# A change to a kernel

A Trainium2 kernel in raw Bass for eight cores. Each change is traced through the code before it is run; then its result is given, and at the end why.

## The inputs

From the reference program:

~~~python
D_MODEL = 1024
BATCH = 8
SEQ = 2048
DEPTH = 1
DEC_BATCH = 128
DEC_SEQ = 1
GLA_HEADS = 4
GLA_DK = 64
GLA_DV = 128
GLA_QK = GLA_HEADS * GLA_DK
GLA_V = GLA_HEADS * GLA_DV
GLA_RANK = 16
GLA_GATE_TEMP = 16.0
SSD_HEADS = 8
SSD_HEADDIM = 64
SSD_INNER = SSD_HEADS * SSD_HEADDIM
SSD_GROUPS = 2
SSD_STATE = 64
CONV_W = 4
SSD_CONV_DIM = SSD_INNER + 2 * SSD_GROUPS * SSD_STATE
CHUNK = 64
EPS = 1e-6
PROJ_SIZES = (GLA_QK, GLA_QK, GLA_V, GLA_V, GLA_RANK, SSD_INNER, SSD_CONV_DIM, SSD_HEADS, D_MODEL, D_MODEL)
IN_DIM = sum(PROJ_SIZES)
def setup_inputs(seed: int = 0) -> dict:
    key = jax.random.key(seed)
    ks = jax.random.split(key, 20)
    f = jnp.float32
    def nrm(k, shape, s):
        return jax.random.normal(k, shape, f) * s
    dt0 = jnp.exp(jax.random.uniform(ks[12], (DEPTH, SSD_HEADS), f, math.log(1e-3), math.log(1e-1)))
    return {
        'x_prompt': nrm(ks[0], (BATCH, SEQ, D_MODEL), 1.0),
        'x_sample': nrm(ks[1], (DEC_BATCH, DEC_SEQ, D_MODEL), 1.0),
        'state_gla': nrm(ks[2], (DEPTH, DEC_BATCH, GLA_HEADS, GLA_DK, GLA_DV), 1.0),
        'state_ssm': nrm(ks[3], (DEPTH, DEC_BATCH, SSD_HEADS, SSD_HEADDIM, SSD_STATE), 0.5),
        'state_conv': nrm(ks[4], (DEPTH, DEC_BATCH, CONV_W - 1, SSD_CONV_DIM), 1.0),
        'norm_g': 1.0 + nrm(ks[5], (DEPTH, D_MODEL), 0.02),
        'w_in': nrm(ks[6], (DEPTH, D_MODEL, IN_DIM), D_MODEL ** -0.5),
        'w_a2': nrm(ks[7], (DEPTH, GLA_RANK, GLA_QK), GLA_RANK ** -0.5),
        'b_a2': nrm(ks[8], (DEPTH, GLA_QK), 0.1),
        'gla_norm_g': 1.0 + nrm(ks[9], (DEPTH, GLA_V), 0.02),
        'conv_w': nrm(ks[10], (DEPTH, CONV_W, SSD_CONV_DIM), CONV_W ** -0.5),
        'conv_b': nrm(ks[11], (DEPTH, SSD_CONV_DIM), 0.01),
        'dt_bias': dt0 + jnp.log(-jnp.expm1(-dt0)),
        'a_log': jnp.log(jax.random.uniform(ks[13], (DEPTH, SSD_HEADS), f, 1.0, 16.0)),
        'd_skip': 1.0 + nrm(ks[14], (DEPTH, SSD_HEADS), 0.1),
        'ssd_norm_g': 1.0 + nrm(ks[15], (DEPTH, SSD_INNER), 0.02),
        'w_br_gla': nrm(ks[16], (DEPTH, GLA_V, D_MODEL), GLA_V ** -0.5),
        'w_br_ssd': nrm(ks[17], (DEPTH, SSD_INNER, D_MODEL), SSD_INNER ** -0.5),
        'w_out': nrm(ks[18], (DEPTH, D_MODEL, D_MODEL), D_MODEL ** -0.5),
        'final_norm_g': 1.0 + nrm(ks[19], (D_MODEL,), 0.02),
    }
~~~

## The kernel

This version passes the check below. Parts that the changes do not touch are left out, as marked.

~~~python
import numpy as np
from contextlib import ExitStack
from itertools import product
import concourse.bass as bass
import concourse.mybir as mybir
from concourse.bass_utils import run_bass_kernel_spmd
F32 = mybir.dt.float32
BF16 = mybir.dt.bfloat16
AF = mybir.ActivationFunctionType
ALU = mybir.AluOpType
AX = mybir.AxisListType
D = 1024
T = 2048
# ... lines 14 to 17 left out
SC = 256
NSC = T // SC
NCH = T // 128
class Sig:
    def __init__(self, sem, keys, step=1):
        self.sem = sem
        self.step = step
        self.count = {k: step * (i + 1) for i, k in enumerate(keys)}
        self.made = 0
    def at(self, *key):
        return self.sem, self.count[key]
    def up(self, *key):
        self.made += self.step
        assert self.count[key] == self.made, (key, self.made)
        return self.sem, self.step
def bc_rows(ap1d, nparts, n, off=0):
    return bass.AP(ap1d.tensor, off, [[0, nparts], [1, n]])
def dap(t, off, pat):
    return bass.AP(t.tensor, off, pat)
def v4(ap, h):
    return ap.rearrange("p (h i) -> p h i", h=h)
SAMPLE_F = {(0, 1): ("qk", "ad"), (0, 2): ("v", "g", "aT"), (0, 3): ("a2", "xc", "buf"), (0, 4): ("z", "u0"), (0, 5): ("u1",),
            (4, 1): ("o",), (7, 1): ("ga0",), (7, 2): ("brg0", "ssum"), (7, 3): ("ga1",), (7, 4): ("brg1",),
            (8, 0): ("gb1",), (8, 1): ("brs1",), (8, 4): ("out0", "out1")}
SAMPLE_T = {(0, 0): ("xnT",), (4, 5): ("ogT",), (7, 6): ("yT",), (8, 3): ("mT",)}
def ring_orders():
    f, c_, t_ = [], [], []
    def conv(s, cc):
        if s < NSC and cc % 2 == 0:
            f.append(("cv", s, cc))
    t_ += [("x", 0), ("x", 1)]
    for cc in range(6):
        conv(0, cc)
# ... lines 51 to 62 stand in the diff
            f += [("out", p - 2, 0, 0), ("out", p - 2, 0, 1)]
        if p == NSC:
            f += [("s", "gb0"), ("s", "brs0")]
        if p + 1 < NSC:
            t_.append(("x", 2 * p + 3))
        if p < NSC:
            c_ += [("cum", 2 * p), ("bcu0", 2 * p), ("bcu1", 2 * p)]
            f += [("kq", p, i) for i in range(4)]
        if 2 <= p:
            f += [("out", p - 2, 1, 0), ("out", p - 2, 1, 1)]
        if p < NSC:
            c_ += [("cum", 2 * p + 1), ("bcu0", 2 * p + 1), ("bcu1", 2 * p + 1)]
        for i in range(8):
            c = 2 * p + i // 4
            if p < NSC:
                if i % 4 == 0:
                    c_ += [("bx", c), ("sc", c), ("a", c, "c")]
                    t_.append(("kb", c))
                    if i:
                        t_.append(("yg", c - 1))
                    f += [("v", c), ("g", c)]
                elif i % 4 == 1:
                    c_ += [("o", c), ("kv", c)]
                    f.append(("z", c))
                elif i % 4 == 2:
                    c_ += [("y", c), ("h", c)]
                else:
                    t_.append(("og", c))
            if 1 <= p <= NSC:
                f += [("gate", p - 1, i), ("br", p - 1, i)]
# ... lines 93 to 95 left out
            t_ += [("s", n) for n in SAMPLE_T.get((p, i), ())]
    return f, c_, t_
RING_F, RING_C, RING_T = ring_orders()
def build_program():
# ... lines 100 to 120 left out
    with ExitStack() as st:
        def sb(name, shape, dt):
            return st.enter_context(nc.sbuf_tensor(name, shape, dt))
# ... lines 124 to 143 left out
        pt = st.enter_context(nc.psum_tensor("pt", [128, 1024], BF16))
# ... lines 145 to 186 left out
        yg = sb("yg", [128, 512], BF16)
        sqj = sb("sqj", [128, 512], BF16)
        ogT = sb("ogT", [128, 2, 4, SC], BF16)
# ... lines 190 to 192 left out
        diffs = [v4(yx[:, :], 4), tg[:, :, :].rearrange("p a (b c) -> p (a b) c", c=128)]
# ... lines 194 to 198 left out
        SS, CC, TT, two = range(NSC), range(NCH), range(NCH), range(2)
# ... lines 200 to 214 left out
        d_xt = [sig("d_xt%d" % i, range(i, NCH, 2), step=16) for i in two]
        xsq = sig("xsq", TT)
        rstd1 = sig("rstd1", keys=[(t, n) for t in range(4) for n in ("ln", "exp")])
        rstd3 = sig("rstd3", keys=[(t, n) for t in range(4, NCH) for n in ("mean", "pow")])
# ... lines 219 to 250 left out
        ogt = sig("ogt", CC); ogc = sig("ogc", CC); ygt = sig("ygt", CC); ygc = sig("ygc", CC)
        d_xr = [sig("d_xr%d" % i, SS, step=16) for i in two]
        gam = sig("gam", SS, range(8)); brm = sig("brm", SS, range(8))
# ... lines 254 to 262 left out
        p_pe = sig("p_pe", keys=[(n,) for n in ["xnT", "qk", "ad", "v", "g", "aT", "a2", "xc", "buf", "z", "u0", "u1", "xcA", "xcB", "o", "ogT",
# ... lines 264 to 270 left out
        p_dve = sig("p_dve", keys=[("xnT",), ("a",), ("dt",), ("a2",), ("buf",)] + [("cv", w, cc) for w in range(4) for cc in range(6)] + [("dA",)]
                    + [k for j in range(8) for k in [("Gu", j)] + [("Gr", j, r) for r in range(4)]]
                    + [("xdt",), ("Hu", 0), ("Hr", 0), ("Hu", 1), ("Hr", 1), ("og",), ("Hu", 2), ("Hr", 2), ("ogT",)]
# ... lines 274 to 280 left out
        e_vgz = {n: sig("e_" + n, range(1), step=16) for n in ("v", "g", "z", "u", "dt", "dA", "ba", "a", "buf")}
# ... lines 282 to 304 left out
        for c in CC:
# ... lines 306 to 319 left out
            freed[("og", c)] = ogc.at(c)
            freed[("yg", c)] = ygc.at(c)
        for n in ("qk", "v", "g", "z", "u0", "u1", "aT", "xcA", "xcB", "o"):
            freed[("s", n)] = p_act.at(n)
        for n in ("xnT", "a2", "buf", "ogT", "ssum", "mT", "out0", "out1"):
# ... lines 325 to 333 left out
        bank_of, before = {}, {}
        for order, ring in ((RING_F, banks[0:3]), (RING_C, banks[3:7]), (RING_T, [pt])):
# ... lines 336 to 354 left out
        ogT_f = ogT[:, 1, :, :].rearrange("p a b -> p (a b)").bitcast(F32)
# ... lines 356 to 373 left out
        cst1 = ogT[0:3, 0, :, :].rearrange("p a b -> p (a b)").bitcast(F32)
# ... lines 375 to 384 left out
        def tensor_program(e):
# ... lines 386 to 401 left out
            def proj_tok(out, c, c0, n):
                if c == 0:
                    weight(c0, c0 + n)
                sl = slice((c % 2) * 128, (c % 2) * 128 + 128)
                for kc in range(8):
                    i = mm(out, xnT[c // 2 % 3][:, kc, sl], w_in_bf[:, kc, c0:c0 + n], kc == 0, kc == 7)
# ... lines 408 to 414 left out
            def conv_proj(s, c0):
                b = v4(take("cv", s, c0)[:, :], 2)
# ... lines 417 to 429 left out
            def cumulate(c):
# ... lines 431 to 434 left out
                for g in range(2):
                    b = v4(take("bcu%d" % g, c)[:, :], 4)
# ... lines 437 to 449 left out
            def sample(p, i):
# ... lines 451 to 470 left out
                elif (p, i) == (0, 3):
# ... lines 472 to 480 left out
                    e.wait_ge(*e_vgz["buf"].at(0))
# ... lines 482 to 495 left out
                elif (p, i) == (4, 5):
                    b = take("s", "ogT")
                    e.wait_ge(*p_dve.at("og"))
                    e.transpose(b[:, 0:64], ogs[0:64, :], ident_bf[0:64, 0:64]).then_inc(*p_pe.up("ogT"))
                elif p == 7 and i in (1, 3):
                    s_proj("ga%d" % (i // 2), C_GA + i // 2 * 512, 512)
                elif p == 7 and i in (2, 4):
                    e.wait_ge(*p_dve.at("ogT"))
# ... lines 504 to 510 left out
                    b = take("s", "yT")
                    e.wait_ge(*p_dve.at("yn1"))
                    e.transpose(b[:, 0:128], ynd[:, :], ident_bf[:, :]).then_inc(*p_pe.up("yT"))
                elif (p, i) == (8, 0):
                    s_proj("gb1", C_GB + 512, 512)
                elif (p, i) == (8, 1):
                    s_branch("brs1", ynT3, wbrs, 1)
                elif (p, i) == (8, 3):
                    b = take("s", "mT")[:, 0:8 * NS].rearrange("p (kc t) -> p kc t", kc=8)
                    e.wait_ge(*p_pool.at("mrg1"))
                    for kc in range(8):
                        ins = e.transpose(b[:, kc, :], xm[:, kc * 128:(kc + 1) * 128], ident_bf[0:NS, 0:NS])
                    ins.then_inc(*p_pe.up("mT"))
                elif (p, i) == (8, 4):
                    e.wait_ge(*p_dve.at("mT"))
                    for half in range(2):
                        b = take("s", "out%d" % half)
                        for kc in range(8):
                            ins = mm(b[0:NS, :], mTs[:, kc, :], wout[:, kc, half * 512:(half + 1) * 512], kc == 0, kc == 7)
                        ins.then_inc(*p_pe.up("out%d" % half))
            def ssd_transpose(c):
                b = take("yg", c)
                e.wait_ge(*ygd.at(c))
                for cc in range(4):
                    i = e.transpose(b[:, cc * 128:(cc + 1) * 128], yg[:, cc * 128:(cc + 1) * 128], ident_bf[:])
                i.then_inc(*ygt.up(c))
            def x_phase(p):
                if p < NSC:
                    proj(take("a", p)[0:16, 0:SC], p, C_A, 16).then_inc(*amm_.up(p))
                    bdt = take("dt", p)[:, 0:16].rearrange("p (t h) -> p t h", t=2)
# ... lines 541 to 546 stand in the diff
                    for cc in range(4):
                        i = e.transpose(b[0:NS, cc * 128:(cc + 1) * 128], xcT[:, cc, :], ident_f[:, :])
                    i.then_inc(*p_pe.up("xcA"))
                    b = take("s", "xcB")
                    for cc in (4, 5):
                        i = e.transpose(b[0:NS, (cc - 4) * 128:(cc - 3) * 128], xcT[:, cc, :], ident_f[:, :])
                    i.then_inc(*p_pe.up("xcB"))
                if p + 1 < NSC:
                    norm_transpose(2 * p + 2)
                if p < NSC:
                    if p == 0:
                        e.wait_ge(*d_wa2.at(0))
                    bv = v4(take("w2", p)[:, :], 2)
                    e.wait_ge(*alrc.at(p))
                    for cc in range(2):
                        i = mm(bv[:, cc, :], wa2[:, cc * 128:(cc + 1) * 128], alr[:, :], True, True)
# ... lines 563 to 570 stand in the diff
                    s_branch("brs0", ynT3, wbrs, 0)
                if p + 1 < NSC:
                    norm_transpose(2 * p + 3)
                if p < NSC:
                    cumulate(2 * p)
                    for i in range(4):
                        b = take("kq", p, i)
                        proj(b[:, 0:SC], p, (C_K, C_Q)[i // 2] + (i % 2) * 128, 128).then_inc(*kqm.up(p, i))
                if 2 <= p:
                    out_proj(p - 2, 1)
                if p < NSC:
                    cumulate(2 * p + 1)
            def recur_a(c):
                s, sl = c // 2, slice((c % 2) * 128, (c % 2) * 128 + 128)
                b = take("bx", c)
                e.wait_ge(*csil.at(s, 6))
                for cc in range(4):
                    i = e.transpose(b[:, cc * 128:(cc + 1) * 128], xsT[s % 2][:, cc, sl], ident_f[:])
                i.then_inc(*bxt.up(c))
                b = take("sc", c)[:, 0:256].rearrange("p (g i) -> p g i", g=2)
                mm(b, BT[s % 2][:, sl], Cpad[s % 2][:, :, sl], True, True).then_inc(*scmm.up(c))
                proj_tok(take("v", c)[:, :], c, C_V, 512).then_inc(*vmm.up(c))
                b = v4(take("a", c, "c")[:, :], 4)
                e.wait_ge(*kqd.at(s, 3))
                for cc in range(2):
                    i = mm(b[:, 2 * cc:2 * cc + 2, :], ktT[:, cc, sl], qpad[:, 2 * cc:2 * cc + 2, sl], True, True)
                i.then_inc(*amm.up(c))
                b = take("kb", c)
                for cc in range(2):
                    e.transpose(b[:, cc * 128:(cc + 1) * 128], ktT[:, cc, sl], ident_bf[:])
                e.transpose(b[:, 256:384], BT[s % 2][:, sl], ident_bf[:]).then_inc(*kbt.up(c))
                proj_tok(take("g", c)[:, :], c, C_G, 512).then_inc(*gmm.up(c))
            def recur_o(c):
                sl = slice((c % 2) * 128, (c % 2) * 128 + 128)
                b = v4(take("o", c)[:, :], 4)
# ... lines 606 to 609 left out
                for h in range(4):
                    mm(b[:, h, :], ATm[:, h, :], vtok[:, h * 128:(h + 1) * 128], True, False)
                    i = mm(b[:, h, :], qpad[:, h, sl], S_bf[:, h // 2, :], False, True)
# ... lines 613 to 636 left out
            def gate_and_branch(s, m):
                ms = slice(m * 128, (m + 1) * 128)
                b = v4(take("gate", s, m)[:, :], 2)
# ... lines 640 to 642 left out
                b = v4(take("br", s, m)[:, :], 2)
                if m == 0:
                    if s == 0:
                        e.wait_ge(*fold.at("s", 3))
                    e.wait_ge(*ogc.at(2 * s + 1))
                    e.wait_ge(*ygc.at(2 * s + 1))
                for i, (w, src) in enumerate(((wbrg, ogT), (wbrs, ygT))):
                    for cc in range(4):
                        ins = mm(b[:, i, :], w[:, cc, ms], src[:, s % 2, cc, :], cc == 0, cc == 3)
                ins.then_inc(*brm.up(s, m))
            def y_phase(p):
                for i in range(8):
# ... lines 655 to 664 left out
                    if p < NSC and i % 4 == 3:
# ... lines 666 to 669 left out
                        ins.then_inc(*ogt.up(c))
                    if i in (0, 2, 4) and p + 1 < NSC:
                        conv_proj(p + 1, i)
                    if p < NSC and i == 4:
                        ssd_transpose(c - 1)
# ... lines 675 to 690 left out
            e.wait_ge(*hup.at(NCH - 1, "add"))
# ... lines 692 to 699 left out
                i = mm(banks[5][0:4, (cc - 4) * 128:(cc - 3) * 128], xbc_raw[:, cc, 0:4], ident_f[:], True, True)
            i.then_inc(*stt_pe.up("c1"))
            x_phase(NSC)
            y_phase(NSC)
            x_phase(NSC + 1)
        def scalar_program(e):
            def act(out, in_, func, **kw):
                return e.activation(out=out, in_=in_, func=func, **kw)
            def copy(out, in_):
                return e.activation(out=out, in_=in_, func=AF.Identity)
            def norm_square(t):
                e.wait_ge(*d_xt[t % 2].at(t))
                if t > 1:
                    e.wait_ge(*xtr.at(t - 2))
                for k in pieces(t // 2 - 2):
                    if t % 2 == 0 and k[1] % 3 == 1:
                        e.wait_ge(*s_st[1].at(*k))
                        e.wait_ge(*piece_read(k))
                if t % 2 and t > 1:
                    e.wait_ge(*csil.at(t // 2 - 1, 6))
                act(xnb[t % 2][:, :], xb[t % 2][:], AF.Square, accum_out=ss[:, t % 2:t % 2 + 1]).then_inc(*xsq.up(t))
            def norm_scale(t):
                e.wait_ge(*(rstd1.at(t, "exp") if t < 4 else rstd3.at(t, "pow")))
                act(xnb[t % 2][:, :], xb[t % 2][:], AF.Identity, scale=sm[:, t % 2:t % 2 + 1]).then_inc(*xns.up(t))
            def normalise(t):
                r = sm[:, t % 2:t % 2 + 1]
                norm_square(t)
                e.wait_ge(*xsq.at(t))
                act(r, ss[:, t % 2:t % 2 + 1], AF.Ln, scale=1.0 / D, bias=EPS).then_inc(*rstd1.up(t, "ln"))
# ... lines 729 to 734 stand in the diff
            def conv_copy(s, c0):
                e.wait_ge(*cvm.at(s, c0))
                if s and c0 == 0:
                    e.wait_ge(*carry.at(s - 1))
                copy(xbc_raw[:, c0:c0 + 2, 3:SC + 3], v4(bank_of[("cv", s, c0)][:, :], 2)).then_inc(*xbcc.up(s, c0))
            def conv_base(s, c0):
                if c0:
                    e.wait_ge(*csil.at(s, c0 - 1))
                else:
                    if s:
                        e.wait_ge(*csil.at(s - 1, 6))
                    e.wait_ge(*xtr.at(2 * s + 1))
                for cc in (c0, c0 + 1):
                    act(cacc[cc % 2][:, :], v4(bank_of[("cv", s, c0)][:, :], 2)[:, cc % 2, :], AF.Identity, scale=cw(3, cc), bias=cb[:, cc:cc + 1]).then_inc(*cvb.up(s, cc))
            def conv_silu(s, cc):
                pb = s % 2
                e.wait_ge(*conv.at(s, cc, 2))
                if cc < 4:
                    act(xsT[pb][:, cc, :], cacc[cc % 2][:, :], AF.Silu).then_inc(*csil.up(s, cc))
                elif cc == 4:
                    act(BT[pb][:, :], cacc[0][:, :], AF.Silu).then_inc(*csil.up(s, 4))
                else:
                    for g in range(2):
                        pr = slice(64 * g, 64 * g + 64)
                        act(Cpad[pb][pr, g, :], cacc[1][pr, :], AF.Silu).then_inc(*csil.up(s, 5 + g))
            def decays(c):
                for g in range(2):
                    pr = slice(64 * g, 64 * g + 64)
                    bv = v4(bank_of[("bcu%d" % g, c)][:, :], 4)
                    e.wait_ge(*dif.at(c, g))
                    if c > 1 and g == 0:
                        e.wait_ge(*ymm.at(c - 2))
                    act(decay[:, c % 2, 4 * g:4 * g + 4, :], diffs[g], AF.Exp).then_inc(*dec.up(c, g))
                    if c > 1 and g == 0:
                        e.wait_ge(*hup.at(c - 2, "mul"))
                    act(ecum[c % 2][pr, :, :], bv[pr, :, :], AF.Exp).then_inc(*ecu.up(c, g))
            def final_square(s, ti):
                e.wait_ge(*res.at(s, ti, 1))
                if s:
                    e.wait_ge(*rstd2.at(s - 1, ti, "mean"))
                act(mrgT[:, :, ti * 128:(ti + 1) * 128], xb[ti][:].rearrange("p (a b) -> p a b", a=8), AF.Square,
                    accum_out=ss[:, 14 + ti:15 + ti]).then_inc(*fsq.up(s, ti))
            def x_phase(p):
# ... lines 778 to 783 stand in the diff
                    e.wait_ge(*e_vgz["g"].at(0))
                    e.wait_ge(*e_vgz["z"].at(0))
                    s_copy(xcs[:, 0:512], "xcA")
                    s_copy(xcs[:, 512:768], "xcB")
                if p < NSC:
                    e.wait_ge(*dtr.at(p))
                    act(dtt[:, :, :], dtt[:, :, :], AF.Exp).then_inc(*dtx.up(p, "e"))
                    if p == 1:
                        e.wait_ge(*p_dve.at("dt"))
                        act(sm[0:NS, 24:32], sm[0:NS, 24:32], AF.Exp).then_inc(*p_act.up("dte"))
                    bv = v4(bank_of[("w2", p)][:, :], 2)
                    e.wait_ge(*w2m.at(p))
                    if p:
                        e.wait_ge(*kqd.at(p - 1, 3))
                        e.wait_ge(*eblc.at(p - 1))
                    else:
                        e.wait_ge(*k_prm.at("nba2"))
                    if p == 1:
                        e.wait_ge(*e_vgz["u"].at(0))
                    for k in pieces(p - 1):
                        if k[1] % 3 % 2 == 0:
                            e.wait_ge(*s_st[0].at(*k))
                            e.wait_ge(*piece_read(k))
                    for cc in range(2):
                        act(eb[:, cc, :], bv[:, cc, :], AF.Exp, scale=-1.0, bias=nba2[:, cc:cc + 1]).then_inc(*ebx.up(p, "e%d" % cc))
                    if p == 1:
                        e.wait_ge(*p_dve.at("a2"))
                        act(a_s, a_s, AF.Exp, scale=-1.0).then_inc(*p_act.up("ae"))
                    e.wait_ge(*dtx.at(p, "e"))
                    act(dtt[:, :, :], dtt[:, :, :], AF.Ln, bias=1.0).then_inc(*dtx.up(p, "ln"))
                    if p == 1:
                        e.wait_ge(*p_act.at("dte"))
                        act(sm[0:NS, 24:32], sm[0:NS, 24:32], AF.Ln, bias=1.0).then_inc(*p_act.up("dtl"))
                    e.wait_ge(*ebx.at(p, "e1"))
                    act(eb[:, :, :], eb[:, :, :], AF.Ln, bias=1.0).then_inc(*ebx.up(p, "ln"))
# ... lines 819 to 826 stand in the diff
                    e.wait_ge(*ebe.at(p))
                    act(enb[:, :, :], bpos[:, :, :], AF.Exp, scale=1.0 / 16).then_inc(*enbe.up(p))
                    if p == 1:
                        e.wait_ge(*p_dve.at("dA"))
                        act(sm[0:NS, 32:40], sm[0:NS, 32:40], AF.Exp).then_inc(*p_act.up("dA"))
                        e.wait_ge(*p_act.at("al"))
                        act(a_s, a_s, AF.Exp, scale=-1.0 / 16).then_inc(*p_act.up("aa"))
                    decays(2 * p)
                if 2 <= p:
                    final_square(p - 2, 0)
                if p < NSC:
                    decays(2 * p + 1)
                if p == NSC:
                    s_tanh(gbS[0], "gb0", "thb0")
                if 2 <= p:
                    final_square(p - 2, 1)
                if p == 0:
                    e.wait_ge(*e_x.at(0))
                    act(xn_s, x_s, AF.Square, accum_out=ss[0:NS, 2:3]).then_inc(*p_act.up("sqx"))
                    e.wait_ge(*p_act.at("sqx"))
                    act(sm[0:NS, 2:3], ss[0:NS, 2:3], AF.Ln, scale=1.0 / D, bias=EPS).then_inc(*p_act.up("lnx"))
                    e.wait_ge(*p_act.at("lnx"))
                    act(sm[0:NS, 2:3], sm[0:NS, 2:3], AF.Exp, scale=-0.5).then_inc(*p_act.up("rx"))
                    e.wait_ge(*p_act.at("rx"))
                    act(xn_s, x_s, AF.Identity, scale=sm[0:NS, 2:3]).then_inc(*p_act.up("xn"))
            def s_copy(dst, name):
                e.wait_ge(*p_pe.at(name))
                copy(dst, bank_of[("s", name)][0:NS, 0:dst.shape[1]]).then_inc(*p_act.up(name))
            def s_tanh(dst, name, key):
                e.wait_ge(*p_pe.at(name))
                act(dst, bank_of[("s", name)][0:NS, :], AF.Tanh, scale=0.5).then_inc(*p_act.up(key))
            def sample(p, i):
# ... lines 859 to 864 left out
                elif (p, i) == (0, 2):
# ... lines 866 to 868 left out
                    copy(alr[0:16, 0:NS], bank_of[("s", "aT")][0:16, 0:NS]).then_inc(*p_act.up("aT"))
                elif (p, i) == (0, 3):
                    e.wait_ge(*p_pe.at("xc"))
                    copy(xcT, bank_of[("s", "xc")][:, 0:6 * NS].rearrange("p (c s) -> p c s", c=6)).then_inc(*p_act.up("xcp"))
# ... lines 873 to 900 left out
                elif (p, i) == (8, 0):
                    e.wait_ge(*ogd.at(NCH - 1))
                    e.wait_ge(*yzd.at(NCH - 1))
# ... lines 904 to 907 left out
            def gate_tanh(p, i):
# ... lines 909 to 913 left out
                act(tg[:, :, :], v4(bank_of[("gate", p - 1, i)][:, :], 2), AF.Tanh, scale=0.5).then_inc(*gth.up(p - 1, i))
            def y_phase(p):
                for i in range(8):
                    c = 2 * p + i // 4
                    sl = slice((c % 2) * 128, (c % 2) * 128 + 128)
                    chunk, gates = p < NSC, 1 <= p <= NSC
                    if chunk and i % 4 == 0:
                        e.wait_ge(*kbt.at(c))
                        if c:
                            e.wait_ge(*kvm.at(c - 1))
                        copy(kpad_diag, pt[:, 0:256].rearrange("p (c h d) -> p c h d", c=2, h=2)).then_inc(*kcp.up(c))
                        if c:
                            e.wait_ge(*hmm.at(c - 1))
                        copy(Bpad_diag, pt[:, 256:384].rearrange("p (g n) -> p g n", g=2)).then_inc(*bcp.up(c))
                        e.wait_ge(*vmm.at(c))
                        copy(vtok[:, :], bank_of[("v", c)][:, :]).then_inc(*vcp.up(c))
                        e.wait_ge(*gmm.at(c))
                        if c:
                            e.wait_ge(*ogd.at(c - 1))
                        act(gt[:, :], bank_of[("g", c)][:, :], AF.Silu).then_inc(*gsil.up(c))
                    if chunk and i % 4 == 1:
                        b = bank_of[("o", c)]
                        e.wait_ge(*omm.at(c))
                        if c:
                            e.wait_ge(*orst.at(c - 1, "mean"))
                        for h in range(4):
                            ins = act(sqj[:, h * 128:(h + 1) * 128], b[:, h * 128:(h + 1) * 128], AF.Square, accum_out=ss[:, 8 + h:9 + h])
                        ins.then_inc(*osq.up(c))
                        e.wait_ge(*zmm.at(c))
                        if c:
                            e.wait_ge(*yzd.at(c - 1))
                        act(zt[:, :], bank_of[("z", c)][:, :], AF.Silu).then_inc(*zsil.up(c))
# ... lines 946 to 951 stand in the diff
                        norm_scale(2 * p + 4)
                    if i in (0, 2, 4) and p + 1 < NSC:
                        conv_copy(p + 1, i)
                        conv_base(p + 1, i)
                    if chunk and i == 4:
                        ssd_copy(c - 1)
                    if chunk and i % 4 == 1:
                        e.wait_ge(*sup.at(c, "mul"))
                        copy(S_bf[:, :, :], S_f[:, :, :]).then_inc(*scp.up(c))
                    if chunk and i % 4 == 2:
                        e.wait_ge(*yzd.at(c))
                        if c:
                            e.wait_ge(*yrst.at(c - 1, "mean"))
                        for g in range(2):
                            ins = act(sqj[:, g * 256:(g + 1) * 256], yx[:, g * 256:(g + 1) * 256], AF.Square, accum_out=ss[:, 12 + g:13 + g])
                        ins.then_inc(*ysq.up(c))
# ... lines 968 to 980 stand in the diff
            e.wait_ge(*k_rep.at("A"))
            act(A_rep[:], A_rep[:], AF.Exp).then_inc(*k_expA.up(0))
            e.wait_ge(*k_zero.at("Bpad"))
            e.wait_ge(*k_prm.at("prm"))
            normalise(2)
            for c0 in (0, 2, 4):
                conv_copy(0, c0)
                if c0:
                    conv_silu(0, c0 - 2)
                    conv_silu(0, c0 - 1)
                conv_base(0, c0)
            conv_silu(0, 4)
            conv_silu(0, 5)
            normalise(3)
            for p in range(NSC):
                x_phase(p)
                y_phase(p)
            x_phase(NSC)
            y_phase(NSC)
            x_phase(NSC + 1)
        def vector_program(e):
            def tt(out, in0, in1, op):
                return e.tensor_tensor(out=out, in0=in0, in1=in1, op=op)
            def ts(out, in0, s1, s2, op0, op1=None):
                if op1 is None:
                    return e.tensor_scalar(out=out, in0=in0, scalar1=s1, scalar2=None, op0=op0)
                return e.tensor_scalar(out=out, in0=in0, scalar1=s1, scalar2=s2, op0=op0, op1=op1)
            def stt(out, in0, scalar, in1, op0, op1):
                return e.scalar_tensor_tensor(out=out, in0=in0, scalar=scalar, in1=in1, op0=op0, op1=op1)
            def norm_evacuate(t):
# ... lines 1011 to 1014 left out
                tt(xnT[s % 3][:, :, (t % 2) * 128:(t % 2) * 128 + 128], pt[:, :].rearrange("p (kc t) -> p kc t", kc=8),
# ... lines 1016 to 1033 left out
            def final_scale(s, ti):
                e.wait_ge(*rstd2.at(s, ti, "pow"))
                if s == 0 and ti == 0:
                    e.wait_ge(*d_fng.at(0))
                stt(xb[ti][:], xb[ti][:], sm[:, 40 + ti:41 + ti], fng_rep[:], ALU.mult, ALU.mult).then_inc(*fin.up(s, ti))
            def differences(c):
# ... lines 1040 to 1046 left out
                for g in range(2):
                    bv = v4(bank_of[("bcu%d" % g, c)][:, :], 4)
                    e.wait_ge(*bcu.at(c, g))
                    if g and c == 2:
                        e.wait_ge(*e_vgz["v"].at(0))
# ... lines 1052 to 1058 left out
            def x_phase(p):
# ... lines 1060 to 1065 left out
                if p < NSC:
# ... lines 1067 to 1074 left out
                    for cc in range(2):
                        for ci in range(2):
                            sl = slice(ci * 128, (ci + 1) * 128)
                            i = e.tensor_tensor_scan(out=bpos[:, cc, sl], data0=ones_f[:, :], data1=eb[:, cc, sl], initial=0.0,
                                                     op0=ALU.mult, op1=ALU.add)
                    i.then_inc(*scan.up(p))
                if 2 <= p:
                    residual(p - 2, 0)
                if p + 1 < NSC:
                    norm_evacuate(2 * p + 3)
                if p < NSC:
                    differences(2 * p)
                    e.wait_ge(*enbe.at(p))
                    for cc in range(2):
                        e.wait_ge(*kqm.at(p, cc))
                        tt(ktT[:, cc, :], bank_of[("kq", p, cc)][:, 0:SC], enb[:, cc, :], ALU.mult).then_inc(*kqd.up(p, cc))
                    for cc in range(2):
                        e.wait_ge(*kqm.at(p, 2 + cc))
                        for hh in range(2):
                            pr = slice(64 * hh, 64 * hh + 64)
                            i = stt(qpad[pr, 2 * cc + hh, :], bank_of[("kq", p, 2 + cc)][pr, 0:SC], 0.125, eb[pr, cc, :], ALU.mult, ALU.mult)
                        i.then_inc(*kqd.up(p, 2 + cc))
                if 2 <= p:
                    residual(p - 2, 1)
                if p < NSC:
                    differences(2 * p + 1)
                if p == NSC + 1:
                    e.wait_ge(*p_pool.at("fr"))
                    stt(xs2, xs2, sm[0:NS, 2:3], fng_rep[0:NS, :], ALU.mult, ALU.mult).then_inc(*p_dve.up("fin"))
                if p == NSC:
# ... lines 1105 to 1111 stand in the diff
            def s_gate(key, gate, tanh, name):
                e.wait_ge(*p_act.at(tanh))
                e.wait_ge(*p_pe.at(name))
                stt(gate, gate, 1.0, bank_of[("s", name)][0:NS, :], ALU.add, ALU.mult).then_inc(*p_dve.up(key))
            def update_gla(k):
                j, S = k[1], piece[k[1] % 3 % 2]
                e.wait_ge(*s_ld[j % 3 % 2].at(*k))
                e.wait_ge(*p_pool.at("kv", j))
                for r in range(4):
                    rs = slice(r * 128, (r + 1) * 128)
                    i = stt(S[:, rs], S[:, rs], a1[:, 4 * j + r:4 * j + r + 1], prod[:, rs], ALU.mult, ALU.add)
                i.then_inc(*p_dve.up("Gu", j))
            def accumulate_gla(k):
                j, S = k[1], piece[k[1] % 3 % 2]
                e.wait_ge(*p_dve.at("Gu", j))
                for r in range(4):
                    rs, q = slice(r * 128, (r + 1) * 128), q1[:, 4 * j + r:4 * j + r + 1]
                    if (j, r) == (0, 0):
                        ts(pacc, S[:, rs], q, None, ALU.mult).then_inc(*p_dve.up("Gr", 0, 0))
                    else:
                        e.wait_ge(*(p_dve.at("Gr", j, r - 1) if r else p_dve.at("Gr", j - 1, 3)))
                        stt(pacc, S[:, rs], q, pacc, ALU.mult, ALU.add).then_inc(*p_dve.up("Gr", j, r))
            def update_ssd(k):
                j, H = k[1], piece[k[1] % 3 % 2]
                e.wait_ge(*s_ld[j % 3 % 2].at(*k))
                e.wait_ge(*p_pool.at("xB", j))
                stt(H, H, dtA2[:, 1:2], prod, ALU.mult, ALU.add).then_inc(*p_dve.up("Hu", j))
            def reduce_ssd(k):
                j = k[1]
                e.wait_ge(*p_pool.at("HC", j))
                e.tensor_reduce(out=y2s[:, j * 8:j * 8 + 8], in_=prod.rearrange("p (q n) -> p q n", q=8), axis=AX.X, op=ALU.add).then_inc(*p_dve.up("Hr", j))
            def sample(p, i):
# ... lines 1144 to 1154 left out
                if (p, i) == (0, 0):
                    e.wait_ge(*p_pe.at("xnT"))
                    tt(xnTs, pt[:, 0:8 * NS].rearrange("p (kc t) -> p kc t", kc=8), ng.unsqueeze(2).broadcast_to([128, 8, NS]), ALU.mult).then_inc(*p_dve.up("xnT"))
# ... lines 1158 to 1162 left out
                elif (p, i) == (0, 3):
                    e.wait_ge(*p_pe.at("a2"))
                    e.wait_ge(*e_vgz["ba"].at(0))
# ... lines 1166 to 1185 left out
                elif (p, i) == (4, 6):
                    e.wait_ge(*p_pe.at("ogT"))
                    e.tensor_copy(out=ogTs, in_=pt[:, 0:64].rearrange("p (s h) -> p h s", h=4)).then_inc(*p_dve.up("ogT"))
# ... lines 1189 to 1211 left out
                elif (p, i) == (7, 7):
                    e.wait_ge(*p_pe.at("yT"))
                    for j in range(2):
                        pr = slice(64 * j, 64 * j + 64)
                        e.tensor_copy(out=ynT3[pr, :, :].rearrange("p (g h) s -> p g h s", g=2),
                                      in_=pt[pr, 0:128].rearrange("p (h j s g) -> p j g h s", h=2, j=2, g=2)[:, j]).then_inc(*p_dve.up("yT%d" % j))
                elif (p, i) == (8, 1):
                    s_gate("gb1", gbS[1], "thb1", "brs1")
                elif (p, i) == (8, 3):
                    e.wait_ge(*p_pe.at("mT"))
                    e.tensor_copy(out=mTs, in_=pt[:, 0:8 * NS].rearrange("p (kc t) -> p kc t", kc=8)).then_inc(*p_dve.up("mT"))
# ... lines 1223 to 1228 left out
            def gate_mul(p, i):
                e.wait_ge(*gth.at(p - 1, i))
                e.wait_ge(*brm.at(p - 1, i))
                stt(tg[:, :, :], tg[:, :, :], 1.0, v4(bank_of[("br", p - 1, i)][:, :], 2), ALU.add, ALU.mult).then_inc(*gmul.up(p - 1, i))
            def y_phase(p):
                for i in range(8):
                    c = 2 * p + i // 4
                    if p < NSC:
                        s, ci = p, c % 2
                        sl = slice(ci * 128, (ci + 1) * 128)
                        dc = decay[:, ci, :, :]
                        if i % 4 == 0:
# ... lines 1241 to 1254 left out
                            tt(ATm[:, :, :], v4(bank_of[("a", c, "c")][:, :], 4),
                               mask_bf[:, :].unsqueeze(1).broadcast_to([128, 4, 128]), ALU.mult).then_inc(*amd.up(c))
                            e.wait_ge(*ecu.at(c, 1))
                            for g in range(2):
                                pr = slice(64 * g, 64 * g + 64)
                                ins = tt(CsT[pr, :, :], ecum[ci][pr, :, :], Cpad[s % 2][pr, g, sl].unsqueeze(1).broadcast_to([64, 4, 128]), ALU.mult)
# ... lines 1261 to 1279 left out
                        elif i % 4 == 2:
                            b = bank_of[("o", c)]
                            e.wait_ge(*orst.at(c, "pow"))
                            e.wait_ge(*gsil.at(c))
                            if c:
                                e.wait_ge(*ogt.at(c - 1))
                            for h in range(4):
                                hs = slice(h * 128, (h + 1) * 128)
                                ins = stt(og[:, hs], b[:, hs], sm[:, 8 + h:9 + h], gt[:, hs], ALU.mult, ALU.mult)
                            ins.then_inc(*ogd.up(c))
                            e.wait_ge(*ymm.at(c))
                            e.wait_ge(*xdd.at(c, 1))
                            tt(yx[:, :], bank_of[("y", c)][:, :], yx[:, :], ALU.add).then_inc(*yxd.up(c))
                            if c:
                                e.wait_ge(*hcp.at(c - 1))
                                e.wait_ge(*hup.at(c - 1, "add"))
                            tt(hT_f[:, :, :], hT_f[:, :, :], ecum[ci][:, :, 127:128].broadcast_to([128, 4, 64]), ALU.mult).then_inc(*hup.up(c, "mul"))
                            e.wait_ge(*yxd.at(c))
                            e.wait_ge(*zsil.at(c))
                            tt(yx[:, :], yx[:, :], zt[:, :], ALU.mult).then_inc(*yzd.up(c))
                            e.wait_ge(*hup.at(c, "mul"))
                            e.wait_ge(*hmm.at(c))
                            tt(hT_f[:, :, :], hT_f[:, :, :], bank_of[("h", c)][:, 0:256].rearrange("p (h q) -> p h q", h=4), ALU.add).then_inc(*hup.up(c, "add"))
                        else:
                            e.wait_ge(*yrst.at(c, "pow"))
                            e.wait_ge(*yzd.at(c))
                            if c:
                                e.wait_ge(*ygt.at(c - 1))
                            for g in range(2):
                                gsl = slice(g * 256, (g + 1) * 256)
                                ins = ts(yg[:, gsl], yx[:, gsl], sm[:, 12 + g:13 + g], None, ALU.mult)
# ... lines 1311 to 1316 stand in the diff
            for n, t in (("S_f", S_f), ("S_bf", S_bf), ("hT_f", hT_f), ("hpad", hpad), ("xbc", xbc_raw), ("qpad", qpad),
                         ("C0", Cpad[0]), ("C1", Cpad[1]), ("kpad", kpad), ("Bpad", Bpad)):
                e.memset(t[:], 0.0).then_inc(*k_zero.up(n))
            e.wait_ge(*k_prmT.at(0))
            e.tensor_copy(out=prm[:], in_=banks[6][:, 0:48]).then_inc(*k_prm.up("prm"))
            e.wait_ge(*k_prm.at("prm"))
            ts(nba2[:], prm[:, 8:10], -1.0, None, ALU.mult).then_inc(*k_prm.up("nba2"))
            e.wait_ge(*k_prm.at("nba2"))
            e.wait_ge(*k_zero.at("Bpad"))
            e.wait_ge(*k_pool.at("ident_bf"))
            norm_evacuate(0)
            norm_evacuate(1)
            for c0 in (0, 2, 4):
                convolve(0, c0)
            e.wait_ge(*k_expA.at(0))
            ts(A_rep[:], A_rep[:], -1.0, None, ALU.mult).then_inc(*k_prm.up("A"))
            e.wait_ge(*k_prm.at("A"))
            for p in range(NSC):
                x_phase(p)
                y_phase(p)
            e.wait_ge(*stt_pe.at("h"))
            e.wait_ge(*ygd.at(NCH - 1))
            e.tensor_copy(out=hout.rearrange("p (g hh) n -> p hh g n", g=2),
                          in_=banks[3][0:64, :].rearrange("p (hh g n) -> p hh g n", hh=4, g=2)).then_inc(*stt_dve.up("h"))
            e.wait_ge(*stt_pe.at("c0"))
            e.tensor_copy(out=cst1, in_=banks[4][0:3, :]).then_inc(*stt_dve.up("c0"))
            e.wait_ge(*stt_pe.at("c1"))
            e.tensor_copy(out=cst2, in_=banks[5][0:3, 0:256]).then_inc(*stt_dve.up("c1"))
            x_phase(NSC)
            y_phase(NSC)
# ... lines 1347 to 1490 left out
        def sync_program(e):
# ... lines 1492 to 1497 left out
            def load_residual(s, ti):
                t = 2 * s + ti
                if t + 6 < NCH:
# ... lines 1501 to 1540 left out
            e.dma_start(out=buf_s, in_=sconv.rearrange("s r c -> (s r) c")).then_inc(*e_vgz["buf"].up(0))
            e.dma_start(out=ba2r, in_=bc_rows(b_a2, NS, 256)).then_inc(*e_vgz["ba"].up(0))
# ... lines 1543 to 1549 left out
            e.dma_start(out=d_v, in_=v_s).then_inc(*e_vgz["v"].up(0))
            e.wait_ge(*p_act.at("g"))
            e.dma_start(out=d_g, in_=g_s).then_inc(*e_vgz["g"].up(0))
            e.wait_ge(*p_act.at("z"))
            e.dma_start(out=d_z, in_=z_s).then_inc(*e_vgz["z"].up(0))
            e.wait_ge(*p_act.at("u1"))
            e.dma_start(out=convs[:, 2, :], in_=u_s).then_inc(*e_vgz["u"].up(0))
# ... lines 1557 to 1562 left out
            e.dma_start(out=d_dt, in_=sm[0:NS, 24:32]).then_inc(*e_vgz["dt"].up(0))
            load_x(7)
            e.wait_ge(*p_act.at("dA"))
            e.dma_start(out=d_dA, in_=sm[0:NS, 32:40]).then_inc(*e_vgz["dA"].up(0))
            e.wait_ge(*p_act.at("aa"))
            e.dma_start(out=d_a, in_=a_s).then_inc(*e_vgz["a"].up(0))
            e.wait_ge(*e_qk.at(0))
            e.wait_ge(*e_vgz["v"].at(0))
            e.wait_ge(*e_vgz["g"].at(0))
# ... lines 1572 to 1575 left out
            e.wait_ge(*e_vgz["a"].at(0))
            e.dma_start(out=split(a1, 2), in_=dap(d_a, 0, [[32, 2], [64, 64], [1, 32]])).then_inc(e_q1.sem, 16)
            for p in range(1, NSC + 2):
                s, ps = p - 2, pieces(p)
                if p == NSC:
                    e.wait_ge(*sup.at(NCH - 1, "mul"))
# ... lines 1582 to 1587 left out
                if p == NSC:
                    e.wait_ge(*bxt.at(NCH - 1))
# ... lines 1590 to 1612 left out
                if p == 3:
                    e.wait_ge(*p_dve.at("Gr", 7, 3))
                    for n in ("z", "dt", "dA"):
                        e.wait_ge(*e_vgz[n].at(0))
# ... lines 1617 to 1628 left out
            e.wait_ge(*e_vgz["u"].at(0))
# ... lines 1630 to 1652 left out
def _in_maps(inputs):
# ... lines 1654 to 1662 left out
    for c in range(8):
# ... lines 1664 to 1669 left out
        maps.append(m)
# ... lines 1671 to 1687 left out
~~~

## The check

Each version is built for the chip and then run in the instruction-level simulator with its race detector on. The run must end, and the outputs must be finite and agree with the reference within bounds. A version can fail by a data race, a semaphore race, a deadlock, NaN or inf, wrong values, a read of memory that it has not written, or a refusal by the build. The simulator fills memory that was never written with NaN and refuses most reads of bytes that still belong to an earlier tile.

## Change 1, to the kernel above

~~~diff
--- before.py
+++ after.py
@@ -51,12 +51,12 @@
     for p in range(NSC + 2):
         if p < NSC:
             f += [("a", p), ("dt", p)]
+        if 1 <= p <= NSC:
+            t_.append(("yg", 2 * p - 1))
         if p == 1:
             f += [("s", "xcA"), ("s", "xcB")]
         if p + 1 < NSC:
             t_.append(("x", 2 * p + 2))
-        if 1 <= p <= NSC:
-            t_.append(("yg", 2 * p - 1))
         if p < NSC:
             f.append(("w2", p))
         if 2 <= p:
@@ -541,6 +541,8 @@
                     for ti in range(2):
                         i = proj_tok(bdt[:, ti, :], 2 * p + ti, C_DT, 8)
                     i.then_inc(*dtm.up(p))
+                if 1 <= p <= NSC:
+                    ssd_transpose(2 * p - 1)
                 if p == 1:
                     e.wait_ge(*p_act.at("xc"))
                     b = take("s", "xcA")
@@ -563,8 +565,6 @@
                     i.then_inc(*w2m.up(p))
                 if 2 <= p:
                     out_proj(p - 2, 0)
-                if 1 <= p <= NSC:
-                    ssd_transpose(2 * p - 1)
                 if p == NSC:
                     s_proj("gb0", C_GB, 512)
                     e.wait_ge(*p_dve.at("yT1"))
@@ -729,6 +729,13 @@
                 e.wait_ge(*rstd1.at(t, "ln"))
                 act(r, r, AF.Exp, scale=-0.5).then_inc(*rstd1.up(t, "exp"))
                 norm_scale(t)
+            def og_copy(c):
+                e.wait_ge(*ogt.at(c))
+                if c > 3 and c % 2 == 0:
+                    e.wait_ge(*brm.at(c // 2 - 2, 7))
+                if c == 2:
+                    e.wait_ge(*e_vgz["a"].at(0))
+                copy(ogT[:, c // 2 % 2, :, (c % 2) * 128:(c % 2) * 128 + 128], v4(pt[:, 0:512], 4)).then_inc(*ogc.up(c))
             def ssd_copy(c):
                 e.wait_ge(*ygt.at(c))
                 copy(ygT[:, c // 2 % 2, :, (c % 2) * 128:(c % 2) * 128 + 128], v4(pt[:, 0:512], 4)).then_inc(*ygc.up(c))
@@ -778,6 +785,8 @@
                 if p < NSC:
                     e.wait_ge(*amm_.at(p))
                     copy(alr[:, :], bank_of[("a", p)][0:16, 0:SC]).then_inc(*alrc.up(p))
+                if 1 <= p <= NSC:
+                    ssd_copy(2 * p - 1)
                 if 1 <= p and p + 1 < NSC:
                     norm_scale(2 * p + 3)
                 if p == 1:
@@ -819,8 +828,6 @@
                     if p == 1:
                         e.wait_ge(*p_act.at("ae"))
                         act(a_s, a_s, AF.Ln, bias=1.0).then_inc(*p_act.up("al"))
-                if 1 <= p <= NSC:
-                    ssd_copy(2 * p - 1)
                 if p < NSC:
                     e.wait_ge(*scan.at(p))
                     act(eb[:, :, :], bpos[:, :, :], AF.Exp, scale=-1.0 / 16).then_inc(*ebe.up(p))
@@ -946,6 +953,8 @@
                     if i in (2, 4, 6) and p + 1 < NSC:
                         conv_silu(p + 1, i - 2)
                         conv_silu(p + 1, i - 1)
+                    if chunk and i == 7 and c < NCH - 1:
+                        og_copy(c)
                     if gates:
                         gate_tanh(p, i)
                     if i == 6 and p + 2 < NSC:
@@ -968,13 +977,8 @@
                         e.wait_ge(*hup.at(c, "add"))
                         copy(hpad[0:64, :, 0:64], hT_f[0:64, :, :])
                         copy(hpad[64:128, :, 64:128], hT_f[64:128, :, :]).then_inc(*hcp.up(c))
-                    if chunk and i % 4 == 3:
-                        e.wait_ge(*ogt.at(c))
-                        if p > 1 and c % 2 == 0:
-                            e.wait_ge(*brm.at(p - 2, 7))
-                        if c == 2:
-                            e.wait_ge(*e_vgz["a"].at(0))
-                        copy(ogT[:, p % 2, :, sl], v4(pt[:, 0:512], 4)).then_inc(*ogc.up(c))
+                    if chunk and (i == 3 or c == NCH - 1 and i == 7):
+                        og_copy(c)
                     sample(p, i)
             normalise(0)
             normalise(1)
@@ -1105,7 +1109,8 @@
                     s_gate("gb0", gbS[0], "thb0", "brs0")
                 if 2 <= p:
                     final_scale(p - 2, 0)
-                    final_scale(p - 2, 1)
+                    if p > NSC:
+                        final_scale(p - 2, 1)
                 if p == 4:
                     e.wait_ge(*e_x2.at(0))
                     ts(xdt2, x2, dtA2[:, 0:1], None, ALU.mult).then_inc(*p_dve.up("xdt"))
@@ -1311,6 +1316,8 @@
                             ins.then_inc(*ygd.up(c))
                     if 1 <= p <= NSC:
                         gate_mul(p, i)
+                    if i == 0 and 2 <= p:
+                        final_scale(p - 2, 1)
                     if i in (1, 3, 5) and p + 1 < NSC:
                         convolve(p + 1, i - 1)
                     sample(p, i)
~~~

### Trace

1. Hunks in diff order.
 - Ring table: `("yg", 2p-1)` moves ahead of `("x", 2p+2)` in RING_T, which has the single PSUM tile `pt`.
 - PE `x_phase`: `ssd_transpose(2p-1)` moves ahead of the xcA/xcB work and `norm_transpose(2p+2)`; its old place is deleted.
 - ScalarE: new helper `og_copy(c)`, touching `pt`, `ogT`, and semaphores ogt, brm, `e_vgz["a"]`, ogc.
 - ScalarE `x_phase`: `ssd_copy(2p-1)` moves ahead of `norm_scale(2p+3)`; old place deleted.
 - ScalarE `y_phase`: at i=7 with c<15, `og_copy` precedes `gate_tanh`; at i=3, and at c=15, it stays late.
 - VectorE: `final_scale(p-2, 1)` moves from `x_phase(p)` to `y_phase(p)`, i=0, after `gate_mul`; p=9 keeps the old place. It touches `xb[1]`, `sm[:,41]`, `fin`.

2. Does the `take` order match the ring? For p=1 the table gives yg 1, x 4, x 5. PE calls `ssd_transpose(1)`, then `norm_transpose(4)`, then `norm_transpose(5)`. For p=7 it is yg 13 only, since p+1<8 fails. For p=8 it is yg 15. For p=0 there is no yg, then x 2, x 3. Each matches, and RING_F is untouched.

3. What does each neighbour in `pt` now wait for? yg(2p-1) follows og(2p-1), freed by `ogc.at(c)`, which ScalarE makes at the end of `y_phase(p-1)`. x(2p+2) follows yg(2p-1), freed by `ygc.at`. x(2p+3) follows x(2p+2), freed by the VectorE evacuation. The bank still has one user at a time, so neither a PE write against a ScalarE read nor a second reader arises.

4. Can the early `ssd_copy(2p-1)` block ScalarE in a cycle? It waits `ygt.at(c)`. PE reaches that transpose after the a and dt projections of p, whose banks were last those of br 6 and gate 7 of the previous phase, unless a hidden line adds an item. Those are freed by gmul and gth of `y_phase(p-1)`. PE also waits `ygd`, made by VectorE at i=7 of the same phase from `yrst` and `yzd`. ScalarE has already issued ysq at i=6. Nothing in this chain needs ScalarE's later `norm_scale(2p+3)`. The amm_ wait of `alr` comes first on PE as well. No cycle.

5. Does `norm_transpose(2p+2)` then starve? Its input xns(2p+2) comes from `norm_scale(2 * p + 4)` at i=6 of the earlier phase, so it needs only ygc, which ScalarE gives early. The transpose of 2p+3 needs `norm_scale(2p+3)`, which follows `ssd_copy` on ScalarE. That is ordered forwards too.

6. Does `ssd_copy` lose a guard by moving? For c=2p-1 it writes `ygT` slot (p-1)%2, columns 128 to 255. The readers of that slot's old contents are the branch matmuls of s=p-3, all done at brm(p-3,7). ScalarE waits `brm.at(c // 2 - 2, 7)` in `og_copy(2p-2)`, at i=3 of `y_phase(p-1)`: for c=12, brm(4,7). That precedes this copy in ScalarE's own queue.
 The move also puts it before the p=1 waits on g, z and u. Could staging data alias slot 0 of `ygT`? The lines defining `g_s`, `z_s` and `u_s` are left out. However, `ssd_copy(0)` writes every cc row of slot 0, columns 0 to 127, during `y_phase(0)` with no such wait, so a whole-slot view there would already be overwritten. Slot 1 is first written by c=2, after those waits. The printed lines show no lost guard.

7. Does the new `og_copy` keep the old indices? `c // 2 % 2` equals p%2, since c is 2p or 2p+1. The old condition `p > 1 and c % 2 == 0` equals c>3 and even. c=2 keeps the wait on a. Operand shapes are unchanged: 4 by 128 bf16 from `pt` into `ogT` in SBUF, by ScalarE, which reads PSUM legally. Each c from 0 to 15 is copied exactly once: even c at i=3, odd c to 13 early at i=7, and 15 late. `ogc.up(c)` therefore counts in order, as its assert demands.

8. Can the early copy at i=7 deadlock against `gate_tanh(p,7)`? ScalarE now waits ogt(c) before issuing tanh 7. PE may place gate and branch 7 before the og transposes. Over three banks, gate 7 takes br 5's bank, freed by gmul(p-1,5), and br 7 takes gate 6's bank, freed by gth(p-1,6). Both come from i below 7, so PE does not need tanh 7. The transposes need ogd(c), made by VectorE at i=6 before gate_mul 6.
 The `pt` predecessor remains to be tested. At p=4, ogT is freed by VectorE sample (4,6), after gate_mul(4,6) whose tanh ScalarE issued at i=6; fine. At p=7, yT is freed by sample (7,7), which follows gate_mul(7,7) and hence tanh(7,7). An early copy there would close a cycle. c is 15 there, `c < NCH - 1` is false, and the copy runs after `gate_tanh`. That exception cuts the cycle.

9. Is `final_scale(s,1)` late for anything? VectorE order for p=2: residual(0,0), residual(0,1), final_scale(0,0), then in `y_phase(2)` gate_mul(2,0) and final_scale(0,1). fin still counts (0,0), (0,1), (1,0). At p=8 it is (6,1) in `y_phase(8)`, then p=9 gives (7,0), (7,1). All pairs are covered.
 Can the sync store of `xb[1]` and the next load hold something that VectorE needs before this point? The next x into `xb[1]` is t=2p+5. `norm_square` of odd t waits csil(t//2-1,6) = csil(p+1,6), issued at i=6, so ScalarE cannot need it by i=0. Piece loads feed `update_gla` and `update_ssd` in `sample`, which comes after i=0's final_scale. The sync order is partly left out, but printed consumers lie later.

10. Are `xb[1]` and `sm[:,41]` still intact then? The next residual into `xb[1]` loads after this output is stored, with fin as its order. The next mean into column 41 follows fsq(s+1,1), which follows residual(s+1,1) on VectorE in `x_phase(p+1)`, after this scale. ScalarE's square of `xb[1]` only reads and precedes rstd2. The wait on `rstd2.at(s, ti, "pow")` moves with the function, so the Trainium skill's warning about a same-engine read of fresh data without a wait does not apply.

11. Weighing: no count, slot or bank disagrees. The riskiest new access is the i=7 `og_copy` ahead of tanh, closed by the `c < NCH - 1` exception and by gth 6 freeing br 7's bank. The remaining doubt is in the left-out sync, pool and alias lines. The forecast is a pass.

Verdict before the run: it passes the check (chance of passing: 83 in 100).

### Result

The version passed the check. It also gave the right result on a Trainium2 chip.

## Why change 1 passed

A near version deadlocked:

~~~text
DeadlockException: Deadlock detected!
simulate(): machine quiescent with 5 timeline(s) still parked — deadlock:
  Core 0: DVE waits for ACT, ACT waits for PE, PE waits for DVE.
  Core 0: DVE is stuck at I-8648 (EventSemaphore, just before kernel.py:1013): gth (Sem203) is 55 and must be >= 56. ACT I-6537 (Activation, kernel.py:707) would add 1, but comes 4 instructions after I-6533, where ACT is stuck; 8 more instructions would add to it.
  Core 0: ACT is stuck at I-6533 (EventSemaphore, just before kernel.py:709): ogt (Sem195) is 15 and must be >= 16. PE I-4761 (Matmult, kernel.py:669) would add 1, but comes 5 instructions after I-4756, where PE is stuck.
[cut]
~~~

From that version to this one:

~~~diff
--- before.py
+++ after.py
@@ -954,5 +954,5 @@
                         conv_silu(p + 1, i - 2)
                         conv_silu(p + 1, i - 1)
-                    if chunk and i == 7:
+                    if chunk and i == 7 and c < NCH - 1:
                         og_copy(c)
                     if gates:
@@ -978,5 +978,5 @@
                         copy(hpad[0:64, :, 0:64], hT_f[0:64, :, :])
                         copy(hpad[64:128, :, 64:128], hT_f[64:128, :, :]).then_inc(*hcp.up(c))
-                    if chunk and i == 3:
+                    if chunk and (i == 3 or c == NCH - 1 and i == 7):
                         og_copy(c)
                     sample(p, i)
~~~

`pt` is the only PSUM tile of RING_T, so each user waits for the last one's reader. In `y_phase(7)` the ring has `yT` at i=6, then og 15 at i=7. VectorE evacuates `yT` in sample (7, 7), which its queue places after the `gth` wait in `gate_mul(7, 7)`. ScalarE must therefore issue `gate_tanh(7, 7)` before it waits for og 15. The condition `c < NCH - 1` keeps that order for c = 15. For the other odd c, nothing before the og transposes needs tanh 7; at p=4, `ogT` is evacuated at (4, 6).

The near version ran `og_copy(15)` before that tanh. Its message shows the ring: VectorE stands at `gth` 55, needing 56, which is key (6, 7). ScalarE stands at `ogt` 15, needing 16, four instructions before the tanh that would add 1. PE waits for VectorE before the transposes. The message cuts PE's semaphore; it is likely the `yT` evacuation, since `ogd` for c = 15 is made at i=6, before VectorE's stuck point.

The rule, from the code and the message: an in-order queue must not wait for a result that needs a later instruction of its own. The version passed in the simulator and gave the right result on a chip.

The trace in hindsight. Step 8 decided it: it followed `yT` through sample (7, 7) to tanh (7, 7), found the cycle for c = 15 and the exception that cuts it, as the near run shows.

Step 4 is false at p=1: "freed by gmul and gth of `y_phase(p-1)`". `y_phase(0)` issues no gate, as gates need `1 <= p`; the bank history holds for p = 2 to 7. At p=8 its "after the a and dt projections of p" is empty too, since `if p < NSC` guards those projections; there the transpose of yg 15 waits for og 15's copy and `ygd`.

Steps 6, 9 and 10 rested partly on left-out lines: the staging views, the sync order and the statistic columns. The pass settles those doubts for this version; the lines themselves stay unseen.

To carry over. When a copy out of a one-tile PSUM ring moves ahead of another instruction on an in-order engine, trace the ring's previous user in every phase, the rare sample entries included, and check that freeing it does not need the instruction overtaken.
